# A change to a kernel

A Trainium2 kernel in Tile. Each change is traced through the code before it is run; then its result is given, and at the end why.

## The inputs

From the reference program:

~~~python
D_MODEL = 1024
BATCH = 1
SEQ = 1024
DEPTH = 1
MIX_WIDTH = D_MODEL
M_HEADS = 4
M_HEAD_DIM = (MIX_WIDTH // 2) // M_HEADS
M_WIDTH = M_HEADS * M_HEAD_DIM
CONV_WIDTH = 4
CHUNK = 64
D_HEADS = 4
D_HEAD_DIM = (MIX_WIDTH // 2) // (2 * D_HEADS)
D_WIDTH = D_HEADS * 2 * D_HEAD_DIM
Q_BLOCK = 128
P_HEADS = 8
N_KEYS = 128
N_EXPERTS = N_KEYS * N_KEYS
P_TOPK = 16
P_QUERY_DIM = 256
P_HALF = P_QUERY_DIM // 2
TOKEN_BLOCK = 128
EPS = 1e-6
NEG = -1e30
kernel_name = "hybrid_mlstm_diffattn_peer_block"
_drawn_inputs = setup_inputs
def setup_inputs(seed: int = 0) -> dict:
    key = jax.random.key(seed)
    ks = jax.random.split(key, 24)
    L, D = DEPTH, D_MODEL
    n_in = 4 * M_WIDTH + 2 * M_HEADS + 3 * D_WIDTH
    nrm = lambda k, shape, s: jax.random.normal(k, shape, jnp.float32) * s
    f_bias = jnp.linspace(3.0, 6.0, M_HEADS, dtype=jnp.float32)
    gate_b = jnp.concatenate([
        nrm(ks[7], (L, M_HEADS), 0.1),
        f_bias[None, :] + nrm(ks[8], (L, M_HEADS), 0.1)], axis=-1)
    return {
        "x": nrm(ks[0], (BATCH, SEQ, D), 1.0),
        "c": nrm(ks[1], (BATCH, D), 1.0),
        "ada_w": nrm(ks[2], (L, D, 6 * D), 0.5 * D ** -0.5),
        "ada_b": nrm(ks[3], (L, 6 * D), 0.02),
        "norm1_g": 1.0 + nrm(ks[4], (L, D), 0.02),
        "w_in": nrm(ks[5], (L, D, n_in), D ** -0.5),
        "conv_w": nrm(ks[6], (L, CONV_WIDTH, 2 * M_WIDTH), CONV_WIDTH ** -0.5),
        "conv_b": nrm(ks[9], (L, 2 * M_WIDTH), 0.02),
        "mlstm_gate_b": gate_b,
        "mlstm_norm_g": 1.0 + nrm(ks[10], (L, M_WIDTH), 0.02),
        "lambda_q1": nrm(ks[11], (L, D_HEAD_DIM), 0.1),
        "lambda_k1": nrm(ks[12], (L, D_HEAD_DIM), 0.1),
        "lambda_q2": nrm(ks[13], (L, D_HEAD_DIM), 0.1),
        "lambda_k2": nrm(ks[14], (L, D_HEAD_DIM), 0.1),
        "diff_norm_g": 1.0 + nrm(ks[15], (L, 2 * D_HEAD_DIM), 0.02),
        "w_out": nrm(ks[16], (L, MIX_WIDTH, D), MIX_WIDTH ** -0.5),
        "norm2_g": 1.0 + nrm(ks[17], (L, D), 0.02),
        "peer_w_query": nrm(ks[18], (L, D, P_HEADS * P_QUERY_DIM), D ** -0.5),
        "peer_sub_keys": nrm(ks[19], (L, P_HEADS, 2, N_KEYS, P_HALF), P_HALF ** -0.5),
        "peer_u": nrm(ks[20], (L, N_EXPERTS, D), D ** -0.5),
        "peer_v": nrm(ks[21], (L, N_EXPERTS, D), 0.1),
        "final_g": 1.0 + nrm(ks[22], (D,), 0.02),
    }
def setup_inputs(seed=0):
    import zlib
    import numpy as np
    out = dict(_drawn_inputs(seed))
    spreads = {}
    factors = {'ada_b': 3.179,
     'norm1_g': 8.0,
     'conv_b': 26.708,
     'mlstm_norm_g': 8.0,
     'lambda_q1': 3.076,
     'lambda_k1': 8.0,
     'lambda_q2': 8.0,
     'lambda_k2': 8.0,
     'diff_norm_g': 8.0,
     'norm2_g': 8.0,
     'peer_w_query': 3.554,
     'peer_sub_keys': 3.564,
     'peer_u': 3.933,
     'peer_v': 3.54,
     'final_g': 8.096}
    for name, (base, spread) in spreads.items():
        noise = np.random.default_rng([zlib.crc32(name.encode()), seed]).standard_normal(out[name].shape)
        drawn = base * np.exp(spread * noise) if base else spread * noise
        out[name] = __import__('jax').numpy.asarray(drawn.astype(out[name].dtype))
    for name, factor in factors.items():
        out[name] = (out[name] * factor).astype(out[name].dtype)
    return out
~~~

## The kernel

This version passes the check below. Parts that the changes do not touch are left out, as marked.

~~~python
import math
from contextlib import ExitStack, contextmanager
import concourse.bass as bass
import concourse.tile as tile
from concourse import mybir
from concourse._compat import with_exitstack
F32 = mybir.dt.float32
F32R = mybir.dt.float32r
F16 = mybir.dt.float16
BF16 = mybir.dt.bfloat16
I32 = mybir.dt.int32
U32 = mybir.dt.uint32
U16 = mybir.dt.uint16
AF = mybir.ActivationFunctionType
OP = mybir.AluOpType
AX = mybir.AxisListType.X
PSUM = bass.MemoryType.PSUM
DRAM = bass.MemoryType.DRAM
P = 128
T = 1024
D = 1024
NC = D // P
EPS = 1e-6
NEG = -1e30
HM = 4
HD = 4
PH = 8
TOPK = 16
LAM0 = 0.8 - 0.6 * math.exp(0.0)
ROWN = [TOPK // (i + 1) for i in range(TOPK)]
# ... lines 31 to 37 stand in the diff
PD = 300000
NBM = max(GROUPS)
def bcast(ap, n=P):
    return bass.AP(tensor=ap.tensor, offset=ap.offset, ap=[[0, n]] + [list(e) for e in ap.ap[1:]])
@with_exitstack
def kernel_body(ctx: ExitStack, tc: tile.TileContext, x, c_col, ada_w, ada_b, ada_bc, n1c,
# ... lines 44 to 56 stand in the diff
        by_tag.update({t: fl for t in ("sv", "si", "s2", "cand", "fv", "fp", "c2", "pos", "sf", "ds", "ii", "jj", "zz",
                                       "g", "ef", "t8")})
        def tile(self, shape, dtype, tag="", **kw):
            return self.by_tag.get(tag, fe).tile(shape, dtype, **({"tag": tag} if tag else {}), **kw)
    fr = Front()
    pv3 = pv.rearrange("(i j) d -> i j d", j=P)
    J, JG = 4, 8
# ... lines 64 to 71 stand in the diff
    nc.vector.tensor_scalar(ident, jp, 0.0, None, op0=OP.is_equal)
    identb = con.tile([P, P], BF16, name="identb")
    nc.vector.tensor_copy(identb, ident)
    mask_lt = con.tile([P, P], BF16, name="mask_lt")
    nc.vector.tensor_scalar(mask_lt, jp, 0.0, NEG, op0=OP.is_lt, op1=OP.mult)
    mask_gt = con.tile([P, P], BF16, name="mask_gt")
    nc.vector.tensor_scalar(mask_gt, jp, 0.0, NEG, op0=OP.is_gt, op1=OP.mult)
    ones = con.tile([P, P], F32, name="ones")
    nc.vector.memset(ones, 1.0)
    sel1 = ones[0:HM, :]
    nid4 = con.tile([HM, HM], F32, name="nid4")
    nc.vector.tensor_scalar(nid4, ident[0:HM, 0:HM], -1.0, None, op0=OP.mult)
# ... lines 84 to 93 left out
    cc = con.tile([P, NC], F32, name="cc")
    nc.sync.dma_start(cc, c_col)
    sc = con.tile([P, NC], F32, name="sc")
# ... lines 97 to 99 left out
    n1 = con.tile([P, NC], F32, name="n1")
    nc.sync.dma_start(n1, n1c)
    n2 = con.tile([P, NC], F32, name="n2")
# ... lines 103 to 117 left out
    lmb = fr.tile([P, 4, 64], F32, tag="t2", name="lmb", bufs=T2)
    for i, l in enumerate((lq1, lk1, lq2, lk2)):
        nc.sync.dma_start(lmb[:, i, :], bcast(l))
    lsum = con.tile([P, 2], F32, name="lsum")
    ljunk = fr.tile([P, 64], F32, tag="t2", name="ljunk", bufs=T2)
    for i in range(2):
        nc.vector.scalar_tensor_tensor(ljunk, lmb[:, 2 * i], 1.0, lmb[:, 2 * i + 1], op0=OP.mult,
                                       op1=OP.mult, accum_out=lsum[:, i:i + 1])
# ... lines 126 to 131 left out
    rows_d = {k: drm.tile([1, D], F32, name=f"row_{k}") for k in ("g1", "g2", "a2", "b2")}
    def mod_sum(g, out):
        tmp = fr.tile([P, 512], F32, tag="t2", name="mtmp", bufs=T2)
        for cb in range(NC):
            w = fr.tile([P, 512], F32, tag="wr", name="wmod", bufs=WB)
# ... lines 137 to 141 left out
            yield
        out.append(tmp)
    def mod_col(g, tmp):
        ps = gbank("ps_mod")
# ... lines 146 to 148 left out
    def mod_row(g, tmp, key, mulrow):
        ps = gbank("ps_modr")
        nc.tensor.matmul(ps[0:1], ones[:, 0:1], tmp, start=True, stop=True)
        r = fr.tile([1, 3, 512], F32, tag="t8", name="mrow", bufs=T8)
# ... lines 153 to 155 left out
        if mulrow is not None:
# ... lines 157 to 159 left out
    def row_tile(src, name):
        r = fr.tile([P, D], F32, tag="kv", name=name, bufs=KV)
# ... lines 162 to 164 left out
    A1 = con.tile([P, NC], F32, name="A1")
    B2 = modc[:, 24:32]
    A2 = con.tile([P, NC], F32, name="A2")
    def mod_first():
        for g in range(4):
            o = []
            for _ in mod_sum(g, o):
                pass
            mod_col(g, o[0])
        nc.vector.scalar_tensor_tensor(A1, modc[:, 8:16], 1.0, n1, op0=OP.add, op1=OP.mult)
    def mod_rest():
        for g in range(4, 12):
            o = []
            yield from mod_sum(g, o)
            if 6 <= g < 10:
# ... lines 180 to 186 stand in the diff
    hT_d = drm.tile([P, NC, NDB * P], F32, name="hT_d")
    x1_d = drm.tile([T, D], F32, name="x1_d")
    kd_d = drm.tile([HD, P, T], F32, name="kd_d")
    vd_d = drm.tile([T, 512], F32, name="vd_d")
    h2_d = drm.tile([T, D], F32, name="h2_d")
    Cst = fr.tile([P, HM, 129], F32, name="Cst")
    mst = con.tile([HM, 1], F32, name="mst")
    nc.vector.memset(mst, 0.0)
    hist = con.tile([P, 8, 3], F32, name="hist")
    nc.vector.memset(hist, 0.0)
    Rst = [fr.tile([P, P], F32, name=f"Rst{i}") for i in range(2)]
    for r in Rst:
# ... lines 199 to 206 left out
    def rms_rstd(src, n, name):
        ms = fr.tile([P, 1], F32, tag="ms", name="ms", bufs=4)
        junk = fr.tile([P, D], BF16, tag="t2", name="junk", bufs=T2)
        nc.scalar.activation(junk[:, :n], src, AF.Square, accum_out=ms)
        nc.vector.tensor_scalar(ms, ms, 1.0 / n, EPS, op0=OP.mult, op1=OP.add)
        sq = fr.tile([P, 1], F32, tag="sq", name="sq", bufs=4)
        r = fr.tile([P, 1], F32, tag="rstd", name=name, bufs=4)
        rsqrt(r, ms, sq)
        return r
    def split(hi, lo, full):
        nc.vector.tensor_copy(hi, full)
        nc.gpsimd.tensor_tensor(lo, full, hi, op=OP.subtract)
    def to_T(rows, nb, c, scale, bias, hT, spill=None):
        ps = bank("ps_tr")
# ... lines 221 to 234 stand in the diff
    def proj(wsrc, col, hT, nb, mode, evac):
        n = nb * P
        m = 4 if mode == "T" else nb
        acc = [bank("ps_pj") for _ in range(2)]
# ... lines 239 to 264 stand in the diff
        ig, z, u, e0 = (gs[i // 2][:, i % 2, :n] for i in range(4))
        nc.scalar.activation(ig, ps[0:HM, :n], AF.Identity, bias=gb[0:HM])
        nc.scalar.activation(z, ps[32:32 + HM, :n], AF.Identity, bias=gb[32:32 + HM])
        nc.scalar.activation(u, z, AF.Abs)
        nc.scalar.activation(e0, u, AF.Exp, scale=-1.0)
        nc.scalar.activation(u, e0, AF.Identity, bias=ones[0:HM, 0:1])
        nc.vector.scalar_tensor_tensor(e0, u, -1.0, e0, op0=OP.add, op1=OP.subtract)
        nc.scalar.activation(u, u, AF.Ln)
        nc.vector.scalar_tensor_tensor(z, z, 0.0, e0, op0=OP.min, op1=OP.add)
        nc.vector.tensor_sub(z, z, u)
        for b in range(nb):
            s = slice(b * P, (b + 1) * P)
# ... lines 277 to 280 left out
    def mlstm_chunk(first, b, a_, b_, qT, kT, v, mo, mix):
# ... lines 282 to 286 left out
        nc.vector.tensor_scalar(R[32:32 + HM], M, mst[:, 0:1], -1.0, op0=OP.subtract, op1=OP.mult)
        nc.vector.scalar_tensor_tensor(R[64:64 + HM], M, -1.0, b_[:, s], op0=OP.mult, op1=OP.subtract)
        nc.vector.tensor_scalar(R[96:96 + HM], a_[:, s], M[:, P - 1:P], None, op0=OP.subtract)
        nM = fr.tile([HM, HM, P], F32, tag="t2", name="nM", bufs=T2)
# ... lines 291 to 297 left out
        ps = bank("ps_R")
# ... lines 299 to 307 left out
        yield
# ... lines 309 to 312 left out
        Dw = fr.tile([P, 512], F32, tag="t2", name="Dw", bufs=T2)
        for h in range(HM):
            nc.scalar.activation(Dw[:, h * P:(h + 1) * P], pb[:, h * P:(h + 1) * P], AF.Exp, bias=acol[:, h:h + 1])
# ... lines 316 to 319 left out
        yield
        num = fr.tile([P, HM, 129], F32, tag="t2", name="num", bufs=T2)
        for hh in range(2):
# ... lines 323 to 328 left out
            else:
                p4 = bank("ps_qc")
                for j in range(2):
                    h = 2 * hh + j
                    nc.tensor.matmul(p4[:, j * 129:j * 129 + 129], qT[:, h, s], Cst[:, h, :], start=True, stop=True)
                    nc.scalar.activation(num[:, h], p4[:, j * 129:j * 129 + 129], AF.Copy, scale=inter[:, h:h + 1])
                nc.vector.tensor_add(num[:, 2 * hh:2 * hh + 2], p3[:, 0:258].rearrange("p (j e) -> p j e", j=2),
                                     num[:, 2 * hh:2 * hh + 2])
        yield
# ... lines 338 to 340 left out
        kw = fr.tile([P, 512], F32, tag="t2", name="kw", bufs=T2)
# ... lines 342 to 356 left out
        yield
# ... lines 358 to 362 left out
        hm = fr.tile([P, HM, P], F32, tag="t2", name="hm", bufs=T2)
        nc.vector.tensor_mul(hm, num[:, :, 0:128], dn[:, 1, :, None].to_broadcast([P, HM, P]))
        ms = fr.tile([P, HM], F32, tag="hms", name="hms", bufs=2)
        for h in range(HM):
            nc.vector.scalar_tensor_tensor(num[:, h, 0:128], hm[:, h], 1.0, hm[:, h], op0=OP.mult, op1=OP.mult,
                                           accum_out=ms[:, h:h + 1])
# ... lines 369 to 375 left out
    class Unit:
        pass
    def att_heads(t0, nb, dq, mix):
        ms = fr.tile([P, NBM, HD], F32, tag="ams", name="ams", bufs=1)
        units = []
        for h in range(HD):
            for b in range(nb):
                u = Unit()
                u.h, u.b, u.i, u.end = h, b, t0 + b, t0 + nb
                u.dq, u.mix, u.ms, u.first, u.units = dq, mix, ms, b == 0, units
                units.append(u)
        return units, ms
    def att_load(u):
        kT = fr.tile([P, T], F32, tag="kv", name="akT", bufs=KV)
        nc.sync.dma_start(kT[:, :u.end * P], kd_d[u.h, :, 0:u.end * P])
        vh = fr.tile([P, 8, P], F32, tag="kv", name="avh", bufs=KV)
# ... lines 392 to 395 left out
    def att_S(u):
# ... lines 397 to 402 left out
        e = fr.tile([P, 2, T], F32, tag="t8", name="ae", bufs=T8)
        st = fr.tile([P, 2, 8], F32, tag="ast", name="ast", bufs=3)
        for p in range(2):
            S = []
            for j, (s0, wd) in enumerate(parts):
                ps = bank("ps_S")
                last = j == npt - 1
                nc.tensor.matmul(ps[:, :wd], u.dq[p * 64:(p + 1) * 64, h, b * P:(b + 1) * P],
                                 kT[p * 64:(p + 1) * 64, s0:s0 + wd], start=True, stop=not last)
                if last:
                    nc.tensor.matmul(ps[:, wd - P:wd], identb, mask_gt, start=False, stop=True)
                nc.vector.tensor_reduce(st[:, p, j:j + 1], ps[:, :wd], axis=AX, op=OP.max)
                S.append(ps)
            if npt == 2:
                nc.vector.tensor_max(st[:, p, 0:1], st[:, p, 0:1], st[:, p, 1:2])
            nc.vector.tensor_scalar(st[:, p, 2:3], st[:, p, 0:1], -SCL, None, op0=OP.mult)
            for j, (s0, wd) in enumerate(parts):
                nc.scalar.activation(e[:, p, s0:s0 + wd], S[j][:, :wd], AF.Exp, scale=SCL, bias=st[:, p, 2:3],
                                     accum_out=st[:, p, 4 + j:5 + j])
        if npt == 2:
            nc.vector.tensor_add(st[:, :, 4], st[:, :, 4], st[:, :, 5])
        nc.vector.reciprocal(st[:, :, 6], st[:, :, 4])
        nc.vector.tensor_mul(st[:, 1, 7:8], st[:, 1, 6:7], nlam)
        nc.scalar.activation(e[:, 0, :w], e[:, 0, :w], AF.Copy, scale=st[:, 0, 6:7])
        nc.vector.scalar_tensor_tensor(e[:, 0, :w], e[:, 1, :w], st[:, 1, 7:8], e[:, 0, :w], op0=OP.mult, op1=OP.add)
        u.e = e
    def att_V(u):
        h, b, i, e = u.h, u.b, u.i, u.e
        po = bank("ps_o")
        for s0 in range(0, i + 1, 4):
# ... lines 433 to 436 left out
            aT = fr.tile([P, 512], F32, tag="t2", name="aT", bufs=T2)
            nc.scalar.activation(aT[:, :m * P], pt[:, :m * P], AF.Copy)
# ... lines 439 to 441 left out
        nc.scalar.activation(mv, po[:, :P], AF.Copy)
        junk = fr.tile([P, P], F32, tag="ajunk", name="ajunk", bufs=1)
        nc.vector.scalar_tensor_tensor(junk, mv, 1.0, mv, op0=OP.mult, op1=OP.mult, accum_out=u.ms[:, b, h:h + 1])
# ... lines 445 to 451 left out
    W8 = NBM * P
    class Group:
        pass
    def group(t0, nb):
        o = Group()
        o.t0, o.nb, o.n = t0, nb, nb * P
        o.tr = [slice((t0 + b) * P, (t0 + b + 1) * P) for b in range(nb)]
        return o
    def front_in(o):
        xn = [fr.tile([P, D], F32, tag="rows", name="xn", bufs=RB) for _ in range(o.nb)]
        for b in range(o.nb):
            nc.sync.dma_start(xn[b], x[o.tr[b], :])
            r = rms_rstd(xn[b], D, "r1")
# ... lines 465 to 475 stand in the diff
            o.dq[:, 2 * f:2 * f + 2, :n], pair(ps, n), AF.Copy))
        kst = fr.tile([P, HD, W8], F32, tag="c8", name="kst", bufs=C8)
        proj(w_in, 2568, o.hT, o.nb, "T", lambda f, ps: nc.scalar.activation(
            kst[:, 2 * f:2 * f + 2, :n], pair(ps, n), AF.Copy))
        nc.sync.dma_start(kd_d[:, :, t0 * P:t0 * P + n].rearrange("h p t -> p h t"), kst[:, :, :n])
    def front_proj(o):
        n, nb, t0 = o.n, o.nb, o.t0
        vst = fr.tile([P, NBM, 512], F32, tag="c8", name="vst", bufs=C8)
        proj(w_in, 3080, o.hT, nb, "R", lambda f, ps: nc.scalar.activation(vst[:, f], ps, AF.Copy))
        nc.sync.dma_start(vd_d[t0 * P:t0 * P + n, :].rearrange("(b p) e -> p b e", p=P), vst[:, :nb])
        o.a_, o.b_ = mlstm_rows(o.hT, nb)
        o.qk = []
        for which in range(2):
            pre = fr.tile([P, 4, 3 + W8], F32, tag="c4", name="pre", bufs=2)
            nc.vector.tensor_copy(pre[:, :, 0:3], hist[:, which * 4:which * 4 + 4])
            proj(w_in, which * 512, o.hT, nb, "T", lambda f, ps: nc.scalar.activation(
                pre[:, 2 * f:2 * f + 2, 3:3 + n], pair(ps, n), AF.Copy))
            nc.vector.tensor_copy(hist[:, which * 4:which * 4 + 4], pre[:, :, n:n + 3])
            q = fr.tile([P, HM, W8], F32, tag="c8", name="qk", bufs=C8)
            for f in range(4):
                g = which * 4 + f
                cv = fr.tile([P, W8], F32, tag="t2", name="cv", bufs=T2)
                nc.vector.tensor_scalar(cv[:, :n], pre[:, f, 0:n], cw[:, g, 0:1], None, op0=OP.mult)
                for i in range(1, 4):
                    nc.vector.scalar_tensor_tensor(cv[:, :n], pre[:, f, i:i + n], cw[:, g, i:i + 1], cv[:, :n],
                                                   op0=OP.mult, op1=OP.add)
                nc.scalar.activation(q[:, f, :n], cv[:, :n], AF.Silu, bias=cb_[:, g:g + 1])
            o.qk.append(q)
        o.v = fr.tile([P, NBM, HM, 129], F32, tag="c4", name="v", bufs=2)
        nc.vector.memset(o.v[:, :, :, 128:129], 1.0)
        proj(w_in, 1024, o.hT, nb, "R", lambda f, ps: nc.scalar.activation(
# ... lines 507 to 514 stand in the diff
        units, ams = att_heads(o.t0, nb, o.dq, o.mix)
        def rec():
            for b in range(nb):
                yield from mlstm_chunk(o.t0 + b == 0, b, o.a_, o.b_, o.qk[0], o.qk[1], o.v, o.mo, o.mix)
                yield
        steps = rec()
        att_S(units[0])
# ... lines 522 to 527 stand in the diff
                next(steps, None)
        for _ in steps:
            pass
# ... lines 531 to 537 stand in the diff
        o.x1 = x1
        for b in range(nb):
            nc.sync.dma_start(x1[b], x[o.tr[b], :])
        g1 = row_tile(rows_d["g1"], "g1r")
        def y_evac(half):
            def f_(f, ps):
                y = fr.tile([P, 512], F32, tag="t2", name="y", bufs=T2)
                sl = slice(half * 512, half * 512 + 512)
                nc.vector.tensor_mul(y, ps, g1[:, sl])
                nc.gpsimd.tensor_tensor(x1[f][:, sl], x1[f][:, sl], y, op=OP.add)
            return f_
        for half in range(2):
            proj(w_out, half * 512, mT, nb, "R", y_evac(half))
    def front_norm2(o):
        x1 = o.x1
        for b in range(o.nb):
# ... lines 554 to 560 stand in the diff
            to_T(x1, o.nb, c, A2[:, c:c + 1], B2[:, c:c + 1], o.h2T, spill)
        rows = [b for b in range(o.nb) if o.t0 + b not in DENSE]
        if rows:
            a2 = row_tile(rows_d["a2"], "a2r")
            b2 = row_tile(rows_d["b2"], "b2r")
            for b in rows:
                nc.vector.tensor_mul(x1[b], x1[b], a2)
                nc.vector.tensor_add(x1[b], x1[b], b2)
                nc.sync.dma_start(h2_d[o.tr[b], :], x1[b])
    def front_keys(o):
        n, nb = o.n, o.nb
        sv = [fr.tile([P, 16, TOPK], F32, tag="sv", name="sv", bufs=NBM) for _ in range(nb)]
        si = [fr.tile([P, 16, TOPK], U16, tag="si", name="si", bufs=NBM) for _ in range(nb)]
        for g in range(4):
            sk = fr.tile([P, 4, P], F32, tag="t2", name="sk", bufs=T2)
            nc.sync.dma_start(sk, skT[:, g * 4:g * 4 + 4, :])
            q = [fr.tile([P, 2, W8], F32, tag="t2", name="qp", bufs=T2) for _ in range(2)]
            proj(wq, g * 512, o.h2T, nb, "T", lambda f, ps: nc.scalar.activation(q[f][:, :, :n], pair(ps, n), AF.Copy))
            for b in range(nb):
# ... lines 580 to 583 left out
                s = fr.tile([P, 4, P], F32, tag="t2", name="s", bufs=T2)
                nc.scalar.activation(s, ps.rearrange("p (f n) -> p f n", f=4), AF.Copy)
# ... lines 586 to 589 left out
        return [route(sv[b], si[b], o.t0 + b in DENSE) for b in range(nb)]
# ... lines 591 to 596 left out
    def route(sv, si, dense):
# ... lines 598 to 610 left out
        KK = PH * TOPK
        pos = fr.tile([P, PH, TOPK], F16, tag="pos", name="pos", bufs=1)
# ... lines 613 to 618 left out
        nc.vector.tensor_tensor(ds[:, 0, :, 1:], sf[:, :, 1:], sf[:, :, :TOPK - 1], op=OP.subtract)
        tab = fr.tile([P, 2, PH, TOPK, TOPK], F16, tag="t8", name="tab", bufs=T8)
        big = fr.tile([P, 2, PH, TOPK, TOPK], F16, tag="t8", name="big", bufs=T8)
        for i in range(2):
            nc.scalar.activation(tab[:, i], ds[:, i, :, :, None].to_broadcast([P, PH, TOPK, TOPK]), AF.Copy)
        over = lambda c: c[:, None].to_broadcast([P, PH, TOPK, TOPK])
        each = lambda v: v[:, :, None, :].to_broadcast([P, PH, TOPK, TOPK])
        ge, pr = big[:, 0], big[:, 1]
        ii = fr.tile([P, 2, KK], F32, tag="ii", name="ii", bufs=2)
        iv = ii.rearrange("p two (h k) -> p two h k", h=PH)
# ... lines 629 to 633 left out
        nc.vector.tensor_tensor(ge, each(pos), over(startc), op=OP.is_ge)
        nc.vector.tensor_tensor(pr, ge, tab[:, 0], op=OP.mult)
        total(iv[:, 0])
        nc.vector.tensor_tensor(pr, ge, over(rown), op=OP.mult)
# ... lines 638 to 640 left out
        nc.vector.tensor_tensor(pr, pr, tab[:, 1], op=OP.mult)
        total(iv[:, 1])
        g = (fr if dense else gat).tile([P, PH, TOPK], F32, tag="g", name="g", bufs=2 if dense else 3)
        nc.vector.tensor_tensor(g, fv, fv[:, :, 0:1].to_broadcast([P, PH, TOPK]), op=OP.subtract)
        nc.scalar.activation(g, g, AF.Exp)
        zz = fr.tile([P, PH], F32, tag="zz", name="zz", bufs=2)
        nc.vector.tensor_reduce(zz, g, axis=AX, op=OP.add)
        nc.vector.reciprocal(zz, zz)
        nc.vector.tensor_tensor(g, g, zz[:, :, None].to_broadcast([P, PH, TOPK]), op=OP.mult)
        return ii, g
    SR = 2
    SL = 32 + 32 * SR
# ... lines 653 to 659 stand in the diff
        ei = gat.tile([P, P], I32, tag="ei", name="ei", bufs=3)
        nc.vector.tensor_copy(ei, ef)
        ps = (bank if tb >= T // P - GROUPS[-1] else gbank)("ps_ei")
        nc.tensor.transpose(ps[:, :P], ef, ident)
        eT = gat.tile([P, P], I32, tag="eT", name="eT", bufs=3)
        nc.vector.tensor_copy(eT, ps[:, :P])
        return ei, eT
    class Block:
        pass
    def g_start(tb, ei, eT, g):
        o = Block()
        o.tb, o.ei, o.eT, o.g = tb, ei, eT, g
# ... lines 672 to 684 stand in the diff
        nc.vector.tensor_mul(w, w, o.g.rearrange("p h k -> p (h k)"))
        o.acc = psg.tile([P, D], F32, tag="ga", name="ga")
        nc.tensor.transpose(o.acc[:, :P], w, ident)
        o.wT = gat.tile([P, 4, 32], F32, tag="wT", name="wT", bufs=2)
        nc.scalar.activation(o.wT, o.acc[:, :P].rearrange("p (q r) -> p q r", q=4), AF.Copy)
    def g_v(o, m):
        r, q = divmod(m, 4)
        t = q * 32 + r
# ... lines 693 to 716 stand in the diff
        nc.scalar.activation(ms, ms, AF.Sqrt)
        r = gat.tile([P, 1], F32, tag="grs", name="grs", bufs=2)
        nc.vector.reciprocal(r, ms)
# ... lines 720 to 738 stand in the diff
        gh = fr.tile([P, KK], F16, tag="gh", name="gh", bufs=1)
        gf = g.rearrange("p h k -> p (h k)")
        nc.vector.tensor_scalar(gh, gf, GSC, None, op0=OP.mult)
        nc.vector.tensor_copy(gs[:, 0], gh)
        nc.vector.scalar_tensor_tensor(gs[:, 1], gf, GSC, gs[:, 0], op0=OP.mult, op1=OP.subtract)
        ps = gbank("ps_gt")
        for i, src in enumerate((ii[:, 0], ii[:, 1], gs[:, 0], gs[:, 1])):
# ... lines 746 to 751 stand in the diff
                oh = fr.tile([P, 4, P, 4], F16, tag="oh", name="oh", bufs=OB)
                t0 = tg * TS + q * 4
# ... lines 754 to 766 stand in the diff
        hw = n // NH
        ah = hw // TS
        hT = de.tile([P, 2, NC, n], F32R, name="dhT")
        for c in range(NC):
            t = dn.tile([P, n], F32, tag="hld", name="hTld", bufs=HB)
            nc.sync.dma_start(t, hT_d[:, c, :])
            nc.scalar.activation(hT[:, 0, c], t, AF.Copy)
            nc.vector.tensor_sub(hT[:, 1, c], t, hT[:, 0, c])
        W = {}
        Gt = {}
        us = {}
        acc = []
        NJ = P // J
        def s_step(g, jj, hf):
            j = g * J + jj
            if j % JG == 0:
                Gt[hf] = de.tile([P, ah, JG, TS], F32, tag=f"G{hf}", name="Gt", bufs=1)
                nc.sync.dma_start(Gt[hf], G_d[hf * ah:(hf + 1) * ah, :, j:j + JG, :].rearrange("a p j t -> p a j t"))
            if hf == 0:
                u = dn.tile([P, NC, P], F32, tag="u", name="u", bufs=2)
                nc.sync.dma_start(u, puT[j])
                us[0] = de.tile([P, 2, NC, P], F32R, tag="us", name="us", bufs=2)
                nc.scalar.activation(us[0][:, 0], u, AF.Copy)
                nc.vector.tensor_sub(us[0][:, 1], u, us[0][:, 0])
                W[j] = dl.tile([P, 2, n], F32R, tag="W", name="W", bufs=6)
            u_ = us[0]
            sl = slice(hf * hw, (hf + 1) * hw)
            ps = gbank("ps_dS")[:, :hw]
            for c in range(NC):
                for i, (a, b) in enumerate(PASSES):
                    nc.tensor.matmul(ps, u_[:, a, c], hT[:, b, c, sl], start=c == 0 and i == 0, stop=c == NC - 1 and i == 2)
            ge = dn.tile([P, hw], F32, tag="ge", name="ge", bufs=2)
            nc.scalar.activation(ge, ps, AF.Gelu)
            gv = ge.rearrange("p (a t) -> p a t", t=TS)
# ... lines 801 to 807 stand in the diff
            v = dn.tile([P, 512], F32, tag="v", name="dv", bufs=3)
            nc.sync.dma_start(v, pv3[:, j, dh * 512:(dh + 1) * 512])
            vs = dn.tile([P, 2, 512], F32R, tag="vs", name="dvs", bufs=3)
            nc.scalar.activation(vs[:, 0], v, AF.Copy)
            nc.vector.tensor_sub(vs[:, 1], v, vs[:, 0])
            w = W[j]
            if not acc:
                acc.append(dl.tile([P, NDB, D], F32, name="dacc"))
            for tb in range(NDB):
                if jj == 0:
                    pacc[tb] = bank("ps_dA")
                for i, (a, b) in enumerate(PASSES):
                    nc.tensor.matmul(pacc[tb], w[:, a, tb * P:(tb + 1) * P], vs[:, b],
                                     start=jj == 0 and i == 0, stop=jj == J - 1 and i == 2)
                if jj == J - 1:
                    o = acc[0][:, tb, dh * 512:(dh + 1) * 512]
                    if g == 0:
                        nc.vector.tensor_copy(o, pacc[tb])
                    else:
                        nc.vector.tensor_add(o, o, pacc[tb])
        for jj in range(J):
            for hf in range(NH):
                s_step(0, jj, hf)
# ... lines 831 to 837 left out
        for b, tb in enumerate(DENSE):
            finish(tb, [acc[0][:, b, 0:512], acc[0][:, b, 512:1024]])
    @contextmanager
    def later(offset):
        tc.cur_priority += offset
        yield
        tc.cur_priority -= offset
    starts = [sum(GROUPS[:i]) for i in range(len(GROUPS))]
    gs = [group(t0, nb) for t0, nb in zip(starts, GROUPS)]
    front_in(gs[0])
    for k, o in enumerate(gs):
        front_proj(o)
        front_mix(o)
        front_out(o)
        if PIPE and k + 1 < len(gs):
# ... lines 853 to 872 stand in the diff
        dense(de, dm, dl)
_OUTS = [((1, 1024, 1024), 'float32')]
def _layouts(i):
    import numpy as np
    col = lambda a, n: np.ascontiguousarray(np.asarray(a).reshape(n, 128).T)
    g = lambda k: np.asarray(i[k])
    return [
        ("x", g("x")[0]),
        ("c", col(g("c"), 8)),
        ("ada_w", g("ada_w")[0]),
        ("ada_b", g("ada_b")),
# ... lines 884 to 905 left out
def kernel(**inputs):
# ... lines 907 to 909 left out
    from concourse import mybir as _mybir
    from concourse.bass_utils import run_bass_kernel_spmd as _run
    nc = _bacc.Bacc("TRN2", target_bir_lowering=False, num_devices=1)
    arrays, args = {}, []
    for name, a in _layouts(inputs):
        a = _np.ascontiguousarray(a)
        arrays[f"in_{name}_dram"] = a
        args.append(nc.dram_tensor(f"in_{name}_dram", a.shape, _mybir.dt.from_np(a.dtype), kind="ExternalInput").ap())
    outs = []
    for i, (shape, dtype) in enumerate(_OUTS):
        dt = _mybir.dt.from_np(_np.dtype(dtype))
        outs.append(nc.dram_tensor(f"out_{i}_dram", shape, dt, kind="ExternalOutput").ap())
# ... lines 922 to 925 left out
~~~

## The check

Each version is built for the chip and then run in the instruction-level simulator with its race detector on. The run must end, and the outputs must be finite and agree with the reference within bounds. A version can fail by a data race, a semaphore race, a deadlock, NaN or inf, wrong values, a read of memory that it has not written, or a refusal by the build. The simulator fills memory that was never written with NaN and refuses most reads of bytes that still belong to an earlier tile. Tile gives a tile its slot at its first write; tiles of one tag take their slots in the order in which the code first writes them, while other ready work may be reordered; a deadlock over slots is found when the kernel is built.

## Change 1, to the kernel above

~~~diff
--- before.py
+++ after.py
@@ -31,7 +31,7 @@
 ROWS = [sum(ROWN[:i]) for i in range(TOPK)]
 NCAND = sum(ROWN)
 GROUPS = [2, 2, 2, 2]
-DENSE = [1, 2, 3, 4, 5]
+DENSE = [2, 3, 4, 5]
 GSC = 2.0 ** 14
 PG = 100000
 PU = 200000
@@ -44,13 +44,15 @@
                              w_in, conv_w, conv_b, gate_b, mngc, lq1, lk1, lq2, lk2, dngc, w_out,
                              n2c, n2r, wq, skT, pu, puT, pv, fg, out, dbg=None):
     nc = tc.nc
+    WS, WB, T2, C8, KV, T8, WSPL, RB, SB, OB, PIPE, HB, WLO, PB, LAG = 3, 7, 7, 4, 2, 2, 4, 3, 1, 2, 0, 2, 0, 5, 2
+    RG, RP = 1.0, 0.7
     pool = lambda name, bufs, **k: ctx.enter_context(tc.tile_pool(name=name, bufs=bufs, **k))
     con = pool("con", 1)
     gat = pool("gat", 1)
     psg = pool("psg", 1, space=PSUM)
     drm = pool("drm", 1, space=DRAM)
     front_ctx = ctx.enter_context(ExitStack())
-    psb = pool("psb", 5, space=PSUM)
+    psb = pool("psb", PB, space=PSUM)
     fe, fm, ft, fl = (front_ctx.enter_context(tc.tile_pool(name=n, bufs=1)) for n in ("fe", "fm", "ft", "fl"))
     class Front:
         by_tag = {"wr": fm, "ws": fm, "mT": fm, "t2": ft}
@@ -64,8 +66,7 @@
     def bank(name):
         return psb.tile([P, 512], F32, tag="b", name=name)
     def gbank(name):
-        return psb.tile([P, 512], F32, tag="pg", name=name, bufs=1)
-    WS, WB, T2, C8, KV, T8, WSPL, RB, SB, OB, PIPE, HB = 3, 7, 7, 4, 2, 2, 4, 3, 2, 2, 0, 2
+        return psb.tile([P, 512], F32, tag="pg", name=name, bufs=6 - PB)
     jp = con.tile([P, P], I32, name="jp")
     nc.gpsimd.iota(jp, pattern=[[1, P]], base=0, channel_multiplier=-1)
     ident = con.tile([P, P], F32, name="ident")
@@ -180,7 +181,21 @@
                 mod_col(g, o[0])
             mod_row(g, o[0], {2: "g1", 3: "b2", 4: "a2", 5: "g2"}[g // 2], n2r if g // 2 == 4 else None)
         nc.vector.scalar_tensor_tensor(A2, modc[:, 32:40], 1.0, n2, op0=OP.add, op1=OP.mult)
-    background = [iter(())]
+    background = []
+    def tick():
+        for w in list(background):
+            w[2] += w[1]
+            while w[2] >= 1.0:
+                w[2] -= 1.0
+                if next(w[0], False) is False:
+                    background.remove(w)
+                    break
+    def drain(which):
+        for w in list(background):
+            if which is None or w[0] is which:
+                for _ in w[0]:
+                    pass
+                background.remove(w)
     NDB = len(DENSE)
     TS = 16
     G_d = drm.tile([NDB * P // TS, P, P, TS], F32, name="G_d")
@@ -221,14 +236,25 @@
         n = nb * P
         for b in range(nb):
             nc.tensor.transpose(ps[:, b * P:(b + 1) * P], rows[b][:, c * P:(c + 1) * P], ident)
-        nc.scalar.activation(hT[:, c, :n], ps[:, :n], AF.Identity, scale=scale, bias=bias)
-        if spill is not None and c % 4 == 3:
+        full = fr.tile([P, NBM * P], F32, tag="t2", name="full", bufs=T2)
+        nc.scalar.activation(full[:, :n], ps[:, :n], AF.Identity, scale=scale, bias=bias)
+        nc.scalar.activation(hT[:, 0, c, :n], ps[:, :n], AF.Identity, scale=scale, bias=bias)
+        nc.vector.tensor_sub(hT[:, 1, c, :n], full[:, :n], hT[:, 0, c, :n])
+        if spill is not None:
             to, lo, w = spill
-            nc.sync.dma_start(hT_d[:, c - 3:c + 1, to:to + w], hT[:, c - 3:c + 1, lo:lo + w])
+            nc.sync.dma_start(hT_d[:, c, to:to + w], full[:, lo:lo + w])
+    wcnt = [0]
     def wsplit(src):
         w = fr.tile([P, 512], F32, tag="wr", name="wr", bufs=WB)
         nc.sync.dma_start(w, src)
-        return w
+        ws = fr.tile([P, 2, 512], F32R, tag="ws", name="ws", bufs=WS)
+        nc.scalar.activation(ws[:, 0], w, AF.Copy)
+        wcnt[0] += 1
+        if wcnt[0] % WSPL == 0:
+            nc.vector.tensor_sub(ws[:, 1], w, ws[:, 0])
+        else:
+            nc.gpsimd.tensor_tensor(ws[:, 1], w, ws[:, 0], op=OP.subtract)
+        return ws
     def pair(ps, n):
         return ps[:, :2 * n].rearrange("p (f n) -> p f n", f=2)
     PASSES = ((0, 0), (1, 0), (0, 1))
@@ -239,26 +265,31 @@
         out = [acc[f // 2][:, f % 2 * n:f % 2 * n + n] for f in range(4)] if mode == "T" else acc
         for kb in range(NC):
             ws = wsplit(wsrc[kb * P:(kb + 1) * P, col:col + 512])
-            next(background[0], None)
+            tick()
             for f in range(m):
-                st, sp = kb == 0, kb == NC - 1
-                if mode == "T":
-                    st, sp = st and f % 2 == 0, sp and f % 2 == 1
-                    nc.tensor.matmul(out[f], ws[:, f * P:(f + 1) * P], hT[:, kb, :n], start=st, stop=sp)
-                else:
-                    nc.tensor.matmul(out[f], hT[:, kb, f * P:(f + 1) * P], ws, start=st, stop=sp)
+                for i, (a, b) in enumerate(PASSES):
+                    st, sp = kb == 0 and i == 0, kb == NC - 1 and i == 2
+                    if mode == "T":
+                        st, sp = st and f % 2 == 0, sp and f % 2 == 1
+                        nc.tensor.matmul(out[f], ws[:, a, f * P:(f + 1) * P], hT[:, b, kb, :n], start=st, stop=sp)
+                    else:
+                        nc.tensor.matmul(out[f], hT[:, b, kb, f * P:(f + 1) * P], ws[:, a], start=st, stop=sp)
         for f in range(2):
             evac(f, acc[f])
-    wg = fr.tile([P, NC, 40], F32, name="wg")
+    wg = fr.tile([P, NC, 40], F32, tag="t2", name="wg", bufs=T2)
     nc.vector.memset(wg, 0.0)
+    wgs = fr.tile([P, 2, NC, 40], F32R, name="wgs")
     with nc.allow_non_contiguous_dma(reason="eight gate columns"):
         nc.sync.dma_start(wg[:, :, 0:HM], w_in[:, 2048:2052].rearrange("(kb p) j -> p kb j", p=P))
         nc.sync.dma_start(wg[:, :, 32:32 + HM], w_in[:, 2052:2056].rearrange("(kb p) j -> p kb j", p=P))
+    split(wgs[:, 0], wgs[:, 1], wg)
     def mlstm_rows(hT, nb):
         n = nb * P
         ps = bank("ps_gate")
         for kb in range(NC):
-            nc.tensor.matmul(ps[0:40, :n], wg[:, kb], hT[:, kb, :n], start=kb == 0, stop=kb == NC - 1)
+            for i, (a, b) in enumerate(PASSES):
+                nc.tensor.matmul(ps[0:40, :n], wgs[:, a, kb], hT[:, b, kb, :n],
+                                 start=kb == 0 and i == 0, stop=kb == NC - 1 and i == 2)
         ab = fr.tile([HM, 2, NBM * P], F32, tag="gab", name="gab")
         gs = [fr.tile([HM, 2, NBM * P], F32, tag="t2", name="gs", bufs=T2) for _ in range(2)]
         a_, b_ = ab[:, 0, :n], ab[:, 1, :n]
@@ -465,11 +496,12 @@
             nc.vector.tensor_scalar(xn[b], xn[b], r, None, op0=OP.mult)
         if o.t0 == 0:
             mod_first()
-        o.hT = fr.tile([P, NC, W8], F32, tag="hT" if PIPE else "mT", name="hT")
+        o.hT = fr.tile([P, 2, NC, W8], F32R, tag="hT" if PIPE else "mT", name="hT")
         for c in range(NC):
             to_T(xn, o.nb, c, A1[:, c:c + 1], B1[:, c:c + 1], o.hT)
         if o.t0 == 0:
-            background[0] = mod_rest()
+            o.mod = mod_rest()
+            background.append([o.mod, 1.0, 0.0])
         n, t0 = o.n, o.t0
         o.dq = fr.tile([P, HD, W8], F32, tag="c8", name="dq", bufs=C8)
         proj(w_in, 2056, o.hT, o.nb, "T", lambda f, ps: nc.scalar.activation(
@@ -507,8 +539,8 @@
             o.v[:, f, :, 0:128], ps.rearrange("p (h e) -> p h e", h=HM), AF.Copy))
         o.mo = fr.tile([P, NBM, 512], F32, tag="c8", name="mo", bufs=C8)
         proj(w_in, 1536, o.hT, nb, "R", lambda f, ps: nc.scalar.activation(o.mo[:, f], ps, AF.Sigmoid))
-        for _ in background[0]:
-            pass
+        if t0 == 0:
+            drain(o.mod)
     def front_mix(o):
         nb = o.nb
         o.mix = [fr.tile([P, D], F32, tag="rows", name="mix", bufs=RB) for _ in range(nb)]
@@ -522,6 +554,8 @@
         for k in range(len(units)):
             if k + 1 < len(units):
                 att_S(units[k + 1])
+            for _ in range(3):
+                tick()
             next(steps, None)
             att_V(units[k])
             if k % 2:
@@ -531,7 +565,7 @@
         att_end(nb, o.mix, ams)
     def front_out(o):
         nb = o.nb
-        mT = fr.tile([P, NC, W8], F32, tag="mT", name="mT")
+        mT = fr.tile([P, 2, NC, W8], F32R, tag="mT", name="mT")
         for c in range(NC):
             to_T(o.mix, nb, c, mng[:, c:c + 1], 0.0, mT)
         x1 = [fr.tile([P, D], F32, tag="rows", name="x1", bufs=RB) for _ in range(nb)]
@@ -554,7 +588,7 @@
             nc.sync.dma_start(x1_d[o.tr[b], :], x1[b])
             r = rms_rstd(x1[b], D, "r2")
             nc.scalar.activation(x1[b], x1[b], AF.Copy, scale=r)
-        o.h2T = fr.tile([P, NC, W8], F32, tag="mT", name="h2T")
+        o.h2T = fr.tile([P, 2, NC, W8], F32R, tag="mT", name="h2T")
         ds = [b for b in range(o.nb) if o.t0 + b in DENSE]
         spill = (DENSE.index(o.t0 + ds[0]) * P, ds[0] * P, len(ds) * P) if ds else None
         for c in range(NC):
@@ -653,7 +687,7 @@
     strips = [gat.tile([P, 4, SL], F32, name=f"strip{q}") for q in range(2)]
     for q in range(2):
         nc.gpsimd.memset(strips[q], 0.0)
-    GB = 3
+    GB = 4
     def indices(ii, tb):
         ef = fr.tile([P, P], F32, tag="ef", name="ef", bufs=1)
         nc.vector.scalar_tensor_tensor(ef, ii[:, 0], 128.0, ii[:, 1], op0=OP.mult, op1=OP.add)
@@ -672,13 +706,18 @@
         return o
     def g_u(o, k):
         if k == 0:
-            o.h2 = gat.tile([P, D], F32, tag="grow", name="h2r", bufs=2)
+            o.h2 = gat.tile([P, D], F32, tag="grow", name="h2r", bufs=1)
             nc.sync.dma_start(o.h2, h2_d[o.tb * P:(o.tb + 1) * P, :])
             o.z = gat.tile([P, P], F32, tag="z", name="z", bufs=2)
         u = gat.tile([P, D], F32, tag="gx", name="gu", bufs=GB)
         nc.gpsimd.indirect_dma_start(out=u, out_offset=None, in_=pu,
                                      in_offset=bass.IndirectOffsetOnAxis(ap=o.ei[:, k:k + 1], axis=0))
-        nc.vector.scalar_tensor_tensor(u, u, 1.0, o.h2, op0=OP.mult, op1=OP.mult, accum_out=o.z[:, k:k + 1])
+        def use():
+            nc.vector.scalar_tensor_tensor(u, u, 1.0, o.h2, op0=OP.mult, op1=OP.mult, accum_out=o.z[:, k:k + 1])
+            if k == P - 1:
+                g_w(o)
+                weighted.append(o)
+        return use
     def g_w(o):
         w = gat.tile([P, P], F32, tag="w", name="w", bufs=2)
         nc.scalar.activation(w, o.z, AF.Gelu)
@@ -693,24 +732,67 @@
         vt = gat.tile([P, D], F32, tag="gx", name="gv", bufs=GB)
         nc.gpsimd.indirect_dma_start(out=vt, out_offset=None, in_=pv,
                                      in_offset=bass.IndirectOffsetOnAxis(ap=o.eT[:, t:t + 1], axis=0))
-        st = strips[(r // SR) % 2]
-        i = r % SR
-        if i == 0 and q == 0:
-            nc.vector.tensor_copy(st[:, :, 31:31 + 32 * SR:32], o.wT[:, :, r:r + SR])
-        for hf in range(2):
-            nc.tensor.matmul(o.acc[q * 32:(q + 1) * 32, hf * 512:(hf + 1) * 512], st[:, q, 31 + 32 * i - r:63 + 32 * i - r],
-                             vt[:, hf * 512:(hf + 1) * 512], start=r == 0, stop=r == 31)
+        def use():
+            st = strips[(r // SR) % 2]
+            i = r % SR
+            if i == 0 and q == 0:
+                nc.vector.tensor_copy(st[:, :, 31:31 + 32 * SR:32], o.wT[:, :, r:r + SR])
+            for hf in range(2):
+                nc.tensor.matmul(o.acc[q * 32:(q + 1) * 32, hf * 512:(hf + 1) * 512],
+                                 st[:, q, 31 + 32 * i - r:63 + 32 * i - r],
+                                 vt[:, hf * 512:(hf + 1) * 512], start=r == 0, stop=r == 31)
+            if m == P - 1:
+                finish(o.tb, [o.acc[:, 0:512], o.acc[:, 512:1024]])
+        return use
+    waiting, weighted, pending = [], [], []
+    def gathers():
+        nu = nv = 0
+        ov = None
+        while True:
+            some = False
+            if ov is None and weighted:
+                ov, nv = weighted.pop(0), 0
+            if ov is not None:
+                pending.append(g_v(ov, nv))
+                some, nv = True, nv + 1
+                while len(pending) > LAG:
+                    pending.pop(0)()
+                if nv == P:
+                    ov = None
+                yield True
+            if waiting and len(weighted) + (ov is not None) < 2:
+                pending.append(g_u(waiting[0], nu))
+                some, nu = True, nu + 1
+                while len(pending) > LAG:
+                    pending.pop(0)()
+                if nu == P:
+                    waiting.pop(0)
+                    nu = 0
+                yield True
+            if not some:
+                if pending:
+                    pending.pop(0)()
+                elif ended:
+                    return
+                yield True
+    ended = []
+    gating = []
+    def all_gates():
+        while gating or not ended:
+            if gating:
+                yield from gates(*gating.pop(0))
+            yield True
     def finish(tb, accs):
         tr = slice(tb * P, (tb + 1) * P)
-        xo = gat.tile([P, D], F32, tag="grow", name="xo", bufs=2)
+        xo = gat.tile([P, D], F32, tag="gx", name="xo", bufs=GB)
         nc.sync.dma_start(xo, x1_d[tr, :])
-        g2 = gat.tile([P, D], F32, tag="grow", name="g2r", bufs=2)
+        g2 = gat.tile([P, D], F32, tag="gx", name="g2r", bufs=GB)
         nc.sync.dma_start(g2, bcast(rows_d["g2"]))
         for hf in range(2):
             sl = slice(hf * 512, hf * 512 + 512)
             nc.vector.tensor_mul(g2[:, sl], accs[hf], g2[:, sl])
         nc.vector.tensor_add(xo, xo, g2)
-        f = gat.tile([P, D], F32, tag="grow", name="fgr", bufs=2)
+        f = gat.tile([P, D], F32, tag="gx", name="fgr", bufs=GB)
         ms = gat.tile([P, 1], F32, tag="gms", name="gms", bufs=2)
         nc.vector.scalar_tensor_tensor(f, xo, 1.0, xo, op0=OP.mult, op1=OP.mult, accum_out=ms)
         nc.vector.tensor_scalar(ms, ms, 1.0 / D, EPS, op0=OP.mult, op1=OP.add)
@@ -720,19 +802,6 @@
         nc.sync.dma_start(f, bcast(fg))
         nc.vector.scalar_tensor_tensor(xo, xo, r, f, op0=OP.mult, op1=OP.mult)
         nc.sync.dma_start(out[tr, :], xo)
-    def gather_stream(blocks):
-        prev = None
-        for o in blocks + [None]:
-            for n in range(P):
-                if prev is not None:
-                    g_v(prev, n)
-                if o is not None:
-                    g_u(o, n)
-            if prev is not None:
-                finish(prev.tb, [prev.acc[:, 0:512], prev.acc[:, 512:1024]])
-            if o is not None:
-                g_w(o)
-            prev = o
     def gates(ii, g, db):
         KK = PH * TOPK
         gs = fr.tile([P, 2, KK], F32, tag="gs", name="gs", bufs=1)
@@ -746,6 +815,16 @@
             nc.tensor.transpose(ps[:, i * P:(i + 1) * P], src, ident)
         dT = fr.tile([P, 4, P], F16, tag="dT", name="dT", bufs=2)
         nc.scalar.activation(dT, ps.rearrange("p (i t) -> p i t", i=4), AF.Copy)
+        last = None
+        def close(oh, stg, tg, q):
+            pg = gbank("ps_g")
+            for r in range(4):
+                for i in (2, 3):
+                    nc.tensor.matmul(pg[:, r * P:(r + 1) * P], oh[:, 0, :, r], oh[:, i, :, r], start=i == 2, stop=i == 3)
+            nc.scalar.activation(stg[:, :, q * 4:q * 4 + 4].rearrange("p j t -> p t j"),
+                                 pg.rearrange("p (t j) -> p t j", t=4), AF.Copy)
+            if q == TS // 4 - 1:
+                nc.sync.dma_start(G_d[db * (P // TS) + tg], stg)
         for tg in range(P // TS):
             stg = fr.tile([P, P, TS], F32, tag="stg", name="stg", bufs=SB)
             for q in range(TS // 4):
@@ -754,13 +833,11 @@
                 cols = lambda i: dT[:, i:i + 2, None, t0:t0 + 4].to_broadcast([P, 2, P, 4])
                 nc.vector.tensor_tensor(oh[:, 0:2], iotah[:, None].to_broadcast([P, 2, P, 4]), cols(0), op=OP.is_equal)
                 nc.vector.tensor_tensor(oh[:, 2:4], oh[:, 1:2].to_broadcast([P, 2, P, 4]), cols(2), op=OP.mult)
-                pg = gbank("ps_g")
-                for r in range(4):
-                    for i in (2, 3):
-                        nc.tensor.matmul(pg[:, r * P:(r + 1) * P], oh[:, 0, :, r], oh[:, i, :, r], start=i == 2, stop=i == 3)
-                nc.scalar.activation(stg[:, :, q * 4:q * 4 + 4].rearrange("p j t -> p t j"),
-                                     pg.rearrange("p (t j) -> p t j", t=4), AF.Copy)
-            nc.sync.dma_start(G_d[db * (P // TS) + tg], stg)
+                if last is not None:
+                    close(*last)
+                last = (oh, stg, tg, q)
+                yield True
+        close(*last)
     def dense(de, dn, dl):
         n = NDB * P
         NH = 2
@@ -801,7 +878,7 @@
             nc.vector.scalar_tensor_tensor(gv, gv, 1.0 / GSC, Gt[hf][:, :, j % JG, :], op0=OP.mult, op1=OP.mult)
             w = W[j]
             nc.scalar.activation(w[:, 0, sl], ge, AF.Copy)
-            nc.gpsimd.tensor_tensor(w[:, 1, sl], ge, w[:, 0, sl], op=OP.subtract)
+            (nc.gpsimd if WLO else nc.vector).tensor_tensor(w[:, 1, sl], ge, w[:, 0, sl], op=OP.subtract)
         pacc = {}
         def v_step(g, dh, jj):
             j = g * J + jj
@@ -853,20 +930,24 @@
             front_in(gs[k + 1])
         front_norm2(o)
         rt = front_keys(o)
-        blocks = []
         for b, (ii, g) in enumerate(rt):
             if o.t0 + b in DENSE:
-                with later(PG):
-                    gates(ii, g, DENSE.index(o.t0 + b))
+                gating.append((ii, g, DENSE.index(o.t0 + b)))
             else:
                 ei, eT = indices(ii, o.t0 + b)
-                blocks.append(g_start(o.t0 + b, ei, eT, g))
-        if blocks:
-            with later(PU):
-                gather_stream(blocks)
+                waiting.append(g_start(o.t0 + b, ei, eT, g))
+        if k == 0:
+            stream = gathers()
+            background.append([stream, RG, 0.0])
+            tables = all_gates()
+            background.append([tables, RP, 0.0])
         if not PIPE and k + 1 < len(gs):
             front_in(gs[k + 1])
+    ended.append(True)
+    drain(tables)
     front_ctx.close()
+    with later(PU):
+        drain(stream)
     with tc.tile_pool(name="de", bufs=1, reuse_waits="tile") as de, \
             tc.tile_pool(name="dm", bufs=1, reuse_waits="tile") as dm, \
             tc.tile_pool(name="dl", bufs=1, reuse_waits="tile") as dl, later(PD):
~~~

### Trace

1. The diff in order.
   - DENSE goes from five blocks to `[2, 3, 4, 5]`, so NDB is 4.
   - Constants: SB goes 2 to 1; PB=5 leaves `psb` at 5 and `pg` at 1; LAG=2, RG=1.0, RP=0.7, WLO=0.
   - `background` becomes a list driven by `tick` and `drain`.
   - `to_T`, `wsplit`, `proj` and `mlstm_rows` move to F32R high/low pairs in three passes. Tag `ws` gains tiles, `mT` doubles, `wg` moves to `t2`, and `wgs` is new.
   - The `hT_d` spill becomes per chunk, from `full`.
   - GB becomes 4, `grow` gets 1 slot, and the tiles of `finish` move to `gx`.
   - `g_u` and `g_v` return delayed `use` closures, and `gathers` and `all_gates` replace `gather_stream` and direct `gates`.
   - `gates` delays `close` by one step. The main loop queues work, then drains `tables`, closes the front pools and drains `stream`.

2. DENSE. Group 0 now has two gathered blocks, so `rows` is [0, 1] there and both reach `h2_d`. Groups 1 and 2 are fully dense. Spill starts are 0 and 256, width 256, in an `hT_d` of 512 columns. Dense gets n=512, hw=256, ah=16, and `pacc` needs 4 of the 5 `b` banks. The indices agree.

3. PSUM banks: `ga` is [P, 1024] fp32, 2 banks; `b` is 5 and `pg` is 1. The total is 8, the count the Trainium skill's PSUM page gives.

4. Do the three passes break the accumulation bits in mode "T"? Two outputs of 256 columns share one bank. At kb=0, f=0, i=0: `st` is true and the bank's bits clear. f=0, i=1 and 2 add. f=1, i=0 has `st` false on clear bits, so it overwrites; i=1, 2 add. At kb=4 all add. At kb=7, f=1, i=2 `sp` is true. The PSUM page states that a matmul without the first flag overwrites where the bit is clear. Mode "R" starts each bank once, at i=0. `mlstm_rows` has one group with start only at kb=0, i=0.

5. Who writes both halves before the matmuls? `ws[:, 0]` comes from ACT, `ws[:, 1]` from Vector or GpSimd, all in SBUF. `hT[:, 0, c, :n]` comes from ACT and `hT[:, 1, c, :n]` from `tensor_sub(full, hi)`; n equals W8 at 256. `wgs` is filled by `split` after the memset and both DMAs of `wg`. GpSimd never touches PSUM here. PASSES is (hi,hi), (lo,hi), (hi,lo), leaving out only lo times lo, the scheme `dense` already uses. The spill reads `full`, complete for each c, and all 8 chunks are written.

6. Generators. `mod_rest` yields None, and `next(w[0], False) is False` is not met by None, so it is not dropped early. Its 64 yields exceed the 2+5 projections × 8 = 56 ticks, and `drain(o.mod)` finishes it before `front_out` reads `g1`. The closures in `g_u` and `g_v` bind per-call locals. `weighted`, `pending` and `ended` exist before their first call.

7. `gathers`, first trips. u0, u1 are appended; u2 makes three, so u0's use runs. After u127, pending is [u126, u127]. Block 1's u0 and u1 pop these, and `g_w(0)` runs with nu=2. Can block 1's `h2` hang in the one-slot `grow`? Its DMA needs the release of block 0's `h2`, whose last reader is u127's use, written later in the code. That use needs only its gathered tile and the old `h2`, so it stays ready work and may go first. Four `gx` slots hold u126, u127, u0, u1. No cycle.

8. `ga` has one slot. Middle: v_i alternates with u_(i+2). At v127 with `waiting` empty, popping u127 runs `g_w(1)` while v126 and v127 of block 0 and `finish(0)` are still to be written. Does the new `acc` close a cycle? Its transpose waits for the release of block 0's `acc`, after `finish(0)` reads it. Those uses need `wT` of block 0, the strips and gathered tiles, and nothing from block 1's `acc`. The transpose is held and the older matmuls are ready.

9. `gx` at `finish(0)`, if no block is waiting: pending holds block 1's v0 and v1, which cannot be consumed before `wT` of block 1. They hold 2 slots; `xo` and `g2r` take the other 2, v126's and v127's. `f` is first written after `tensor_add(xo, xo, g2)`, the last read of `g2`, so it can take that slot. Exactly 4 of 4. With block 6 waiting, pending is [v0 of block 1, u1 of block 6], again two, and u1 needs only `h2` of block 6. This closes with no slot to spare.

10. `ei`, `eT`, `g` have 3 slots for blocks 0, 1, 6, 7. Block 7's `eT` waits for block 0's v gathers, and its `g` for `g_w(0)`. Neither depends on block 7. Block 7's transpose sits in tag `b`, not in `ga`, so block 0's chain is not held.

11. The gates' `ii` and `g` have 2 slots. Blocks 4 and 5 wait for the transposes of blocks 2 and 3. A group gives 13×8+24=128 ticks, about 90 steps at 0.7, against about 66 for two blocks, so these are traced before the next routing. `oh` has two slots: the new one, the last one, then `close`. `stg` with SB=1: the next one's first write is in its own `close`, after the former one's DMA is issued, so the early `tile()` call costs nothing. The final `close(*last)` writes tg=7.

12. End: `ended` is set, `tables` drains before `front_ctx.close()`, and `stream` then uses only `gat`, `psg` and DRAM. `gathers` returns only with `pending`, `waiting` and `weighted` empty, so block 7 reaches `finish`. The `dense` reads of `G_d` follow all writes.

13. Space: `ws` adds 12 KiB, `mT` 8 KiB, `wgs` 2.5 KiB; the old `wg` gives back 1.25 KiB and `stg` 8 KiB; `gx` and `grow` cancel at 4 KiB. The net is about 13 KiB. The total rests on lines left out and cannot be formed; it remains the main doubt for the build.

14. Weighing: no certain fault appeared. The riskiest new accesses are the early `g_w` into the single `ga` slot and `finish` inside `gx`. They are closed by the independence of block 0's remaining uses and by `f` being first written after `tensor_add(xo, xo, g2)`. The forecast is that the version builds and agrees, with space and slot deadlock as the residual risks.

Verdict before the run: it passes the check (chance of passing: 75 in 100).

### Result

The version passed the check.

## Why change 1 passed

A near version deadlocked:

~~~text
DeadlockException: Deadlock detected!
Tile ps_g_7151 (needed by I-7152, InstMatmult from kernel.py::817) is waiting for a slot of tag 'pg' of pool 'psb' (bufs=1); all of that tag's slots are held by ps_g_7092.
Tile stg_7050 (needed by I-7101, InstActivation from kernel.py::818) is waiting for a slot of tag 'stg' (without tag= or offset=, a tile's tag is its name) of pool 'fe' (bufs=1); all of that tag's slots are held by stg_7034.
Tile oh_7148 (needed by I-7149, InstTensorTensor from kernel.py::828) is waiting for a slot of tag 'oh' (without tag= or offset=, a tile's tag is its name) of pool 'fe' (bufs=2); all of that tag's slots are held by oh_7076, oh_7089.
[cut]
~~~

From that version to this one (the hunks that bear on the fault; 2 others are left out):

~~~diff
--- before.py
+++ after.py
@@ -777,9 +777,15 @@
                 yield True
     ended = []
+    gating = []
+    def all_gates():
+        while gating or not ended:
+            if gating:
+                yield from gates(*gating.pop(0))
+            yield True
     def finish(tb, accs):
         tr = slice(tb * P, (tb + 1) * P)
-        xo = gat.tile([P, D], F32, tag="grow", name="xo", bufs=2)
+        xo = gat.tile([P, D], F32, tag="gx", name="xo", bufs=GB)
         nc.sync.dma_start(xo, x1_d[tr, :])
-        g2 = gat.tile([P, D], F32, tag="grow", name="g2r", bufs=2)
+        g2 = gat.tile([P, D], F32, tag="gx", name="g2r", bufs=GB)
         nc.sync.dma_start(g2, bcast(rows_d["g2"]))
         for hf in range(2):
@@ -927,5 +933,5 @@
         for b, (ii, g) in enumerate(rt):
             if o.t0 + b in DENSE:
-                background.append([gates(ii, g, DENSE.index(o.t0 + b)), RP, 0.0])
+                gating.append((ii, g, DENSE.index(o.t0 + b)))
             else:
                 ei, eT = indices(ii, o.t0 + b)
@@ -934,11 +940,11 @@
             stream = gathers()
             background.append([stream, RG, 0.0])
+            tables = all_gates()
+            background.append([tables, RP, 0.0])
         if not PIPE and k + 1 < len(gs):
             front_in(gs[k + 1])
-    for w in list(background):
-        if w[0] is not stream:
-            drain(w[0])
+    ended.append(True)
+    drain(tables)
     front_ctx.close()
-    ended.append(True)
     with later(PU):
         drain(stream)
~~~

The riskiest place is `gates`, which now keeps `last` (an `oh` tile and an open `stg`) across `yield True`. With `stg` and `pg` at one slot, two dense blocks must never alternate. `yield from gates(*gating.pop(0))` in `all_gates` finishes one block, including its `close(*last)`, before the next begins.

The near version appended a separate `gates(...)` generator per block, and `tick` advanced both. Its message fits. One block's close wrote `ps_g_7092`: eight matmuls, then I-7101, the activation into `stg_7050`, which waits for `stg_7034`. That tile is likely the other block's, released only after its fourth quad and `nc.sync.dma_start(G_d[...], stg)`. That block's next close likely needs `ps_g_7151`, and `pg` is held by `ps_g_7092`. This closes the cycle. `oh_7076` and `oh_7089` fill `oh`, likely one pending tile per block, so `oh_7148` waits too.

The deciding rule is in the task's terms and the message: a slot frees only after its tile's last use, and same-tag tiles are first written in code order. In the passing version the next `stg` is first written after the previous one's DMA. The build found the deadlock, so no program reached a chip.

The trace in hindsight. Step 11 came nearest: it followed `oh`, `stg` and the delayed `close` correctly, but for one block at a time. It never cited the `yield from` that makes this true, so the decisive risk was assumed away.

Step 9: "pending is [v0 of block 1, u1 of block 6]". If block 6 is waiting by then, the list at `finish(0)` is [u0 of 6, v0 of 1]; still two tiles.

Step 12: "uses only `gat`, `psg` and DRAM". `g_w` also reads `ident` from `con`, which stays open.

The 13.25 KiB growth recounts; step 13's total rested on left-out lines, and the pass settles it, as it does the doubts over `ga` and `gx` slots.

To carry over. When a generator keeps tiles or a half-filled staging tile across a yield, check whether two instances can be advanced alternately, and trace their shared one-slot tags as if they were.
